# A change to a kernel

A Trainium2 kernel in raw Bass. Each change is traced through the code before it is run; then its result is given, and at the end why.

## The inputs

From the reference program:

~~~python
D_MODEL = 1024
BATCH = 1
SEQ = 512
DEPTH = 1
MIX_WIDTH = D_MODEL
ATT_WIDTH = MIX_WIDTH // 2
RWKV_WIDTH = MIX_WIDTH - ATT_WIDTH
HD_ATT = 64
H_ATT = ATT_WIDTH // HD_ATT
HD_RWKV = 64
H_RWKV = RWKV_WIDTH // HD_RWKV
Q_LORA = 256
KV_LATENT = 128
IDX_HEADS = 8
IDX_DIM = 64
TOPK_MAX = 256
Q_BLOCK = 128
NUM_BUCKETS = 32
MAX_DISTANCE = 128
DECAY_LORA = 64
AAA_LORA = 64
GATE_LORA = 160
GN_EPS = 64e-5
ATT_COLS = Q_LORA + KV_LATENT + IDX_DIM + IDX_HEADS
RWKV_COLS = 3 * RWKV_WIDTH + DECAY_LORA + AAA_LORA + GATE_LORA
IN_COLS = ATT_COLS + RWKV_COLS
D_FF = -(-8 * D_MODEL // 768) * 256
NORM_EPS = 1e-6
DEPTH_2 = 2
CHUNK = 64
RMS_EPS = 1e-6
D_FF_2 = 2816
POOL_WINDOWS = (2, 4, 8, 16)
POOL_GROUP = D_MODEL // 8
POOL_WIDTH = POOL_GROUP * len(POOL_WINDOWS)
FOX_HEADS = 8
FOX_HEAD_DIM = D_MODEL // (2 * FOX_HEADS)
FOX_WIDTH = FOX_HEADS * FOX_HEAD_DIM
AB_IN = POOL_WIDTH + 3 * FOX_WIDTH + FOX_HEADS
AB_MIX = POOL_WIDTH + FOX_WIDTH
MLA_HEADS = 16
MLA_V = 64
def setup_inputs(seed=0):
    out = dict(first_inputs(seed))
    for name, value in second_inputs(seed + 1).items():
        if name != "x":
            out[name + "_2"] = value
    return out
def setup_inputs(seed=0):
    import zlib
    import numpy as np
    out = dict(_drawn_inputs(seed))
    spreads = {}
    factors = {'mix_post_norm': 2.98,
     'ffn_post_norm': 3.696,
     'q_norm': 4.289,
     'kv_norm': 4.446,
     'idx_k_norm': 4.831,
     'w_decay_up': 8.0,
     'a0': 3.581,
     'k_k': 8.0,
     'k_a': 3.007,
     'ln_x_gain': 4.314,
     'ln_x_bias': 8.0,
     'mla_q_norm_2': 8.0,
     'mla_kv_norm_2': 8.0}
    for name, (base, spread) in spreads.items():
        noise = np.random.default_rng([zlib.crc32(name.encode()), seed]).standard_normal(out[name].shape)
        drawn = base * np.exp(spread * noise) if base else spread * noise
        out[name] = __import__('jax').numpy.asarray(drawn.astype(out[name].dtype))
    for name, factor in factors.items():
        out[name] = (out[name] * factor).astype(out[name].dtype)
    return out
~~~

## The kernel

This version passes the check below. Parts that the changes do not touch are left out, as marked.

~~~python
import math
from collections import namedtuple
from contextlib import ExitStack
import numpy as np
import concourse.bass as bass
from concourse import mybir
F32 = mybir.dt.float32
F32R = mybir.dt.float32r
I32 = mybir.dt.int32
ALU = mybir.AluOpType
ACT = mybir.ActivationFunctionType
AX = mybir.AxisListType
P = 128
T = 512
D = 1024
KD = D // P
F = 2816
KF = F // P
HD = 64
TB = T // P
C = 64
# ... lines 22 to 29 left out
WC = 256
# ... lines 31 to 39 left out
ROWS_A = (("ada_b", 48), ("mix_pre_norm", 8), ("c", 8), ("mix_post_norm", 8), ("ffn_pre_norm", 8), ("ffn_post_norm", 8),
          ("q_norm", 2), ("kv_norm", 1), ("w0", 4), ("a0", 4), ("k_k", 4), ("k_a", 4), ("r_k", 4),
          ("ln_x_gain", 4), ("ln_x_bias", 4))
ROWS_B = (("norm_ffn_2", 32), ("norm_mix_2", 16), ("norm_final_2", 8), ("mla_q_norm_2", 2), ("mla_kv_norm_2", 1),
# ... lines 44 to 46 left out
    at, out = base, {}
# ... lines 48 to 51 left out
COL, _end = columns(ROWS_A, 0)
_colb, PAR_W = columns(ROWS_B, P)
COL.update(_colb)
FIRST_ROWS = 3
N_A, N_B, N_1 = (sum(n for _, n in rows) for rows in (ROWS_A, ROWS_B, ROWS_A[:FIRST_ROWS]))
# ... lines 57 to 63 left out
class Plan:
    def __init__(self):
        self.segments, self.order, self.n, self.mark, self.splits = {}, [], 0, 0, 0
    def add(self, name, count, src, marks=2, split=True, frees=None, halves=False):
# ... lines 68 to 74 left out
    def place(self):
        halves = [(r // 2 - 2 * RING, r, None) for r in range(2 * RING)]
        self.slots, self.before, self.parts, self.count, self.half = [], [], [], [], []
        loaded = [0] * 2 * RING
        for s in self.order:
            for c in range(s["count"]):
# ... lines 81 to 83 left out
                half = bool(s["halves"])
# ... lines 85 to 110 left out
class Core:
    def __init__(self, nc, ctx, io, plan):
        self.nc, self.ctx, self.io, self.plan = nc, ctx, io, plan
        sb = lambda name, shape, dt=F32: ctx.enter_context(nc.sbuf_tensor(name, shape, dt))
        sem = lambda name: ctx.enter_context(nc.semaphore(name))
        self.const = sb("const", [P, CONST_W])
        self.par = sb("par", [P, PAR_W])
        self.mod = sb("mod", [P, 48])
        self.coef = sb("coef", [P, 64])
        self.x_squares, self.post_inv, self.next_inv, self.last_pair = (self.coef[:, a:b] for a, b in ((56, 60), (40, 44), (44, 48), (48, 50)))
        self.x = sb("x", [P, KD, T])
        self.h = sb("h", [P, KD, T])
        self.warm = sb("warm", [P, 1])
# ... lines 124 to 126 left out
        self.banks = ctx.enter_context(nc.psum_tensor("bank", [P, 8, 512], F32))
        self.bank = [self.banks[:, i, :] for i in range(8)]
        self.loaded = [sem(f"chunk_loaded{i}") for i in range(2 * RING)]
        self.tiles_done, self.high_done, self.low_done = sem("tiles_done"), sem("high_done"), sem("low_done")
# ... lines 131 to 136 left out
    def k(self, name):
        a, b = CONST[name]
        return self.const[:, a:b]
    def p(self, name, i=0):
        return self.par[:, COL[name] + i:COL[name] + i + 1]
    def keep_clock(self, pe, bank, n):
        for _ in range(n):
            pe.matmul(bank[:, 0:P], self.k("ident"), self.k("ident"), start=True, stop=True)
    def stream(self, sp, upto):
        for n in range(self.issued, min(upto, self.plan.n)):
            for old in self.plan.before[n]:
                o = self.plan.at(old)
                if o["frees"]:
                    sp.wait_ge(*self.released[old])
                elif o["split"]:
                    sp.wait_ge(self.low_done, o["split0"] + old - o["n0"] + 1)
                else:
                    sp.wait_ge(self.tiles_done, self.plan.used(old))
            self.load(sp, n)
        self.issued = max(self.issued, min(upto, self.plan.n))
    def raw(self, n):
        r = self.plan.slots[n]
        return self.ring[:, r // 2, r % 2 * SLOT // 2:SLOT if not self.plan.half[n] else (r % 2 + 1) * SLOT // 2]
    def wait_loaded(self, e, n):
        e.wait_ge(self.loaded[self.plan.slots[n]], self.plan.count[n])
    def load(self, sp, n):
        at = 0
# ... lines 164 to 169 left out
class SumOfSquares:
    def __init__(self, K, st, tag, src, dst, bank):
        self.K, self.src, self.dst, self.bank = K, src, dst, bank
        self.s_sq, self.s_add, self.s_sum = st.sems(f"{tag}_squared", f"{tag}_added", f"{tag}_summed")
    def square(self, k):
        self.K.nc.scalar.activation(self.dst[k], self.src[k], ACT.Square).then_inc(self.s_sq, 1)
# ... lines 176 to 185 left out
        K, d = self.K, self.dst
# ... lines 187 to 194 left out
        K = self.K
        K.nc.scalar.activation(K.warm[:, :], K.k("eps")[:, 0:1], ACT.Sqrt)
class Rstd:
    def __init__(self, K, st, tag, bank, out, width, sums=None):
        self.K, self.bank, self.out, self.width, self.sums = K, bank, out, width, sums
        self.col = st.sb(f"{tag}_root", [P, TB])
        self.value = K.bank[out][:, :]
        self.s_root, self.s_inv, self.s_out = st.sems(f"{tag}_root", f"{tag}_inverse", f"{tag}_spread")
    def root(self, act):
        K = self.K
        if self.sums:
            act.wait_ge(self.sums.s_sum, 1)
        K.nc.scalar.activation(self.col[:, :], K.bank[self.bank][:, 0:TB], ACT.Sqrt, bias=K.k("eps")[:, 0:1],
                               scale=1.0 / self.width).then_inc(self.s_root, 1)
# ... lines 209 to 212 left out
        K = self.K
# ... lines 214 to 222 left out
    def __init__(self, K, st, gain, exact=False):
        self.K, self.gain, self.exact = K, gain, exact
        self.s_sq, self.s_hh, self.s_lo, self.s_acc = st.sems("next_squared", "next_high", "next_low", "next_squares_added")
    def scalar(self, k):
        K = self.K
# ... lines 228 to 232 left out
        K = self.K
# ... lines 234 to 238 left out
        K = self.K
# ... lines 240 to 246 left out
class PostNorm:
    def __init__(self, K, st, coef, acc, sq):
        self.K, self.coef, self.acc, self.sq, self.col = K, coef, acc, sq, st.sb("post_col", [P, TB])
        self.s_sq, self.s_sum, self.s_root, self.s_inv, self.s_spread, self.s_x = st.sems(
            "post_squared", "post_summed", "post_root", "post_inverse", "post_spread", "x")
    def squares(self, act, prev):
        K = self.K
# ... lines 254 to 258 left out
        K = self.K
# ... lines 260 to 274 left out
    def root(self, act):
        K = self.K
# ... lines 277 to 281 left out
    def scale(self, dve, k):
        K = self.K
# ... lines 284 to 288 left out
        K = self.K
        K.nc.vector.tensor_tensor(K.x[:, k, :], K.bank[4 + 2 * (k % 2)][:, :], K.x[:, k, :], ALU.add).then_inc(self.s_x, 1)
class MixSums:
    def __init__(self, K, st, coef, room):
        self.K, self.coef = K, coef
        self.acc, self.sq, self.scaled, self.cross = room[0:3], room[3:5], room[5:7], room[7:9]
        self.s_h, self.s_sq, self.s_cross, self.s_acc, self.s_pair, self.s_own, self.s_sum, self.s_root = st.sems(
            "h", "squared", "crossed", "added", "pair", "own_sums", "sums", "root")
    def scalar(self, n, bank):
        K, act = self.K, self.K.nc.scalar
# ... lines 299 to 307 left out
        K = self.K
# ... lines 309 to 314 left out
        K, c = self.K, self.coef(KD - 1)
# ... lines 316 to 330 left out
        K, last, ones = self.K, (KD - 1) % 2, self.K.k("ones")
# ... lines 332 to 347 left out
    def root(self, act):
        K = self.K
# ... lines 350 to 354 left out
class MixNorm:
    def __init__(self, K, st, coef, gain, shift):
        self.K, self.coef, self.gain, self.shift = K, coef, gain, shift
        self.s_u, self.s_root, self.s_inv, self.s_post, self.s_norm, self.s_h = st.sems(
            "new_squares", "root", "inverse", "post_spread", "norm_spread", "normed")
    def spread(self, pe):
        K = self.K
        for col, bank, s, first in ((K.post_inv, 5, self.s_post, None), (K.next_inv, 7, self.s_norm, self.s_inv)):
# ... lines 363 to 368 left out
        K, v = self.K, self.K.nc.vector
# ... lines 370 to 379 left out
    def root(self, act):
        K = self.K
        act.wait_ge(self.s_u, 1)
        K.nc.scalar.activation(K.next_inv, K.next_inv, ACT.Sqrt, bias=K.k("eps")[:, 0:1], scale=1.0 / D).then_inc(self.s_root, 1)
# ... lines 384 to 387 left out
        K, v = self.K, self.K.nc.vector
# ... lines 389 to 403 left out
    def __init__(self, K, sec, st, first, defer=None, post=None, source=None, mix=None, given=None):
        self.K, self.nc, self.defer, self.source = K, K.nc, defer, source
# ... lines 406 to 426 left out
        self.s_hh, self.s_hl, self.s_hl2 = st.sems("feat_high", "feat_low_even", "feat_low_odd")
    def high(self, act, name, r, words=SLOT):
        K, s = self.K, self.K.plan.segments[name]
# ... lines 430 to 441 left out
        K, s = self.K, self.K.plan.segments[name]
# ... lines 443 to 455 left out
        K, c = self.K, self.nc.scalar.copy
# ... lines 457 to 471 left out
        K = self.K
# ... lines 473 to 480 left out
        K = self.K
# ... lines 482 to 493 left out
        K, source, c = self.K, self.source, self.nc.scalar.copy
# ... lines 495 to 498 left out
        for at, k in enumerate(source.order):
# ... lines 500 to 505 left out
        K, source, v = self.K, self.source, self.nc.vector
        n = self.pieces
        source.make(dve, source.order[0])
        for at, k in enumerate(source.order):
# ... lines 510 to 525 left out
        K, s = self.K, self.K.plan.segments[name]
# ... lines 527 to 540 left out
        K = self.K
# ... lines 542 to 556 left out
        K, v = self.K, self.nc.vector
# ... lines 558 to 582 left out
        K = self.K
# ... lines 584 to 586 left out
        K = self.K
# ... lines 588 to 591 left out
        K = self.K
# ... lines 593 to 602 left out
        K = self.K
# ... lines 604 to 612 left out
    def feature(self, pe, k, wait, cols=slice(0, T)):
# ... lines 614 to 631 left out
    last, n = None, 0
# ... lines 633 to 640 left out
        last = pe.matmul(out, al, bh, start=False, stop=stop and cur is None)
# ... lines 642 to 663 left out
        last = pe.matmul(out, a, b, start=start and n == 0, stop=stop and n == len(pairs) - 1)
    return last
def stage(K, name):
# ... lines 667 to 678 left out
    st.sb = lambda n, shape, dt=F32: st.enter_context(nc.sbuf_tensor(f"{name}_{n}", shape, dt))
# ... lines 680 to 682 left out
    def __init__(self, K, name, hidden=False):
        self.K, self.st, self.parts, self.act = K, stage(K, name), [], None
# ... lines 685 to 742 left out
class Modulation:
    def __init__(self, K, st, name, first, at=0, count=None, rows=(6, 7), turned=5):
        self.K, self.nc, self.name, self.first = K, K.nc, name, first
        self.seg = K.plan.segments[name]
        self.at, self.count, self.rows, self.turned = at, count or self.seg["count"], rows, turned
        self.row = st.sb("row", [P, 2, WC])
        self.zero = st.sb("mod_zero", [P, WC])
        self.s_silu, self.s_row, self.s_turned, self.s_clear = st.sems("silu_c", "row_out", "row_turned", "mod_cleared")
    def begin(self, pe):
        K = self.K
# ... lines 753 to 755 left out
        if self.first == 0:
            pe.wait_ge(self.s_silu, 1)
    def turn(self, pe, r):
        K = self.K
        pe.wait_ge(self.s_row, r - self.at + 1)
        for m in range(2):
            at = self.first + 2 * r + m
            last = pe.matmul(K.bank[self.turned][:, at:at + 1], self.row[:, r % 2, m * P:(m + 1) * P], K.k("ones")[:, 0:1], start=True, stop=True)
        last.then_inc(self.s_turned, 1)
    def chunk(self, pe, r):
        K = self.K
# ... lines 767 to 769 left out
        for half in range(2):
# ... lines 771 to 774 left out
        last.then_inc(K.tiles_done, 1)
# ... lines 776 to 784 left out
    def silu(self):
        K = self.K
        self.nc.scalar.activation(K.coef[:, 0:8], K.par[:, COL["c"]:COL["c"] + 8], ACT.Silu).then_inc(self.s_silu, 1)
    def clear(self):
        self.nc.vector.memset(self.zero[:, :], 0.0).then_inc(self.s_clear, 1)
    def row_out(self, act, r):
        K = self.K
        act.wait_ge(K.tiles_done, self.seg["mark0"] + r + 1)
        self.nc.scalar.activation(self.row[:, r % 2, :], K.bank[self.rows[r % 2]][:, 0:WC], ACT.Copy).then_inc(self.s_row, 1)
    def vector(self, dve):
        K, v, mod, coef = self.K, self.nc.vector, self.K.mod, self.K.coef
        par = lambda name: K.par[:, COL[name]:COL[name] + KD]
# ... lines 797 to 802 left out
class ModulationSums:
    BANK = 6
    def __init__(self, K, st, R, name, first, at, count):
        self.K, self.R, self.nc, self.first = K, R, K.nc, first
        self.seg = K.plan.segments[name]
        self.at, self.count = at, count
        self.row = st.sb("mod_rows", [P, WC])
        self.s_clear, self.s_row, self.s_turned = st.sems("mod_cleared", "mod_row", "mod_turned")
    def clear(self, dve):
        K, R, v = self.K, self.R, self.nc.vector
# ... lines 813 to 817 left out
            v.tensor_tensor(R.sel[:, :], K.k("ident")[:, 0:n], K.k("ident")[:, 32:32 + n], ALU.add)
            for g in (2, 3):
                dve.drain()
                v.tensor_tensor(R.sel[:, :], R.sel[:, :], K.k("ident")[:, 32 * g:32 * g + n], ALU.add)
        v.memset(K.bank[self.BANK][:, 0:WC], 0.0)
        dve.drain()
        v.memset(self.row[:, 0:1], 0.0).then_inc(self.s_clear, 1)
    def chunk(self, pe, r):
        K, n, last_r = self.K, self.seg["n0"] + self.at + r, self.count - 1
# ... lines 827 to 830 left out
        for half in range(2):
            for g in range(4):
                k = 4 * half + g
                last = pe.matmul(K.bank[self.BANK][32 * g:32 * g + self.count, 0:WC], self.R.pad[:, k, last_r - r:last_r - r + self.count],
                                 w[:, k, :], start=r == half == 0, stop=r == last_r and half == 1)
        last.then_inc(K.tiles_done, 1)
    def row_out(self, act):
        act.wait_ge(self.K.tiles_done, self.seg["mark0"] + self.at + self.count)
        self.nc.scalar.copy(self.row[:, :], self.K.bank[self.BANK][:, 0:WC]).then_inc(self.s_row, 1)
    def turn(self, pe):
        pe.wait_ge(self.s_row, 1)
        for m in range(2):
            at = WC + m * self.count
            last = pe.matmul(self.K.bank[self.BANK][:, at:at + self.count], self.row[:, m * P:(m + 1) * P], self.R.sel[:, :], start=True, stop=True)
        last.then_inc(self.s_turned, 1)
    def vector(self, dve):
        K, n = self.K, self.count
# ... lines 848 to 850 left out
        turned = K.bank[self.BANK][:, WC:WC + 2 * n].rearrange("p (m r) -> p r m", r=n)
        return self.nc.vector.tensor_tensor(v(K.mod[:, a:a + 2 * n]), turned, v(K.par[:, a:a + 2 * n]), ALU.add)
    def factors(self):
        K, v, mod, coef = self.K, self.nc.vector, self.K.mod, self.K.coef
        par = lambda name: K.par[:, COL[name]:COL[name] + KD]
        v.tensor_tensor(coef[:, 16:24], mod[:, 16:24], par("mix_post_norm"), ALU.mult)
        v.scalar_tensor_tensor(coef[:, 24:32], mod[:, 32:40], 1.0, par("ffn_pre_norm"), ALU.add, ALU.mult)
        v.tensor_tensor(coef[:, 32:40], mod[:, 40:48], par("ffn_post_norm"), ALU.mult)
class FirstPart:
    GROUPS = KD // 2
    def __init__(self, K, sec, follows, M, sq, wuq, room):
        self.K, self.nc, self.M, self.sq = K, K.nc, M, sq
        st = sec.part("first")
        self.seg = K.plan.segments["mod1"]
        self.split = Split(K, sec, st, follows)
        self.hh, self.hl = self.split.hh, self.split.hl
        self.rows, self.root, self.row = st.sb("rows", [P, 2, P]), st.sb("root", [P, TB]), (M.wa, M.g)
        rkv = M.rkv[:, :, :].rearrange("p a b -> p (a b)")
        self.xin = rkv[:, 0:TB * D].rearrange("p (t n) -> p t n", n=D)
        words = 2 * O_R
        flat = (rkv[:, 8 * T:8 * T + words], rkv[:, 8 * T + D:8 * T + D + words], wuq[:, :, :].rearrange("p a b -> p (a b)")[:, 0:words],
                room[:, 0:2, :].rearrange("p a b -> p (a b)")[:, 0:words])
        self.raw, self.iwt = flat, room[:, :, :].rearrange("p a b -> p (a b)")[0:8, 3 * T + KD * 72:4 * T + KD * 72]
        self.wh, self.wl = ([w[:, 1, j * D:j * D + words] for j in range(2)] for w in (sec.wh, sec.wl))
        self.s_x, self.s_w = [st.sem(f"x_in{t}") for t in range(TB)], [st.sem(f"latent_weights_in{j}") for j in range(self.GROUPS)]
        (self.s_ident, self.s_zero, self.s_rows1, self.s_rows2, self.s_turn1, self.s_turn2, self.s_par, self.s_clear, self.s_silu, self.s_root, self.s_inv,
         self.s_spread) = st.sems("ident", "rows_zero", "first_rows", "late_rows", "first_rows_turned", "late_rows_turned", "par", "mod_cleared", "silu_c",
                                  "root", "inverse", "spread")
        (self.s_xt, self.s_xv, self.s_xa, self.s_row, self.s_turned, self.s_h, self.s_hh, self.s_lo, self.s_wh, self.s_wl, self.s_done, self.s_latent,
         self.s_latent_sq) = st.sems("x_turned", "x_vector", "x_scalar", "mod_row", "mod_turned", "feature", "feature_high", "feature_low", "latent_high",
                                     "latent_low", "rows_multiplied", "latents_out", "latents_squared")
        self.first = None
        sec.add(self)
    def rows_in(self, e, which, group, at, sem):
        n = 0
        for name, cnt in group:
            for dst, src in param_rows(self.K.io, name, cnt, self.rows, which, at):
                e.dma_start(dst, src).then_inc(sem, 16)
                n += 1
            at += cnt
        return n
    def weights_in(self, sp, j):
        w_in = self.K.io["w_in"][0].rearrange("(k p) n -> p k n", p=P)
        sp.dma_start(self.raw[j].rearrange("p (k n) -> p k n", n=O_R), w_in[:, 2 * j:2 * j + 2, 0:O_R]).then_inc(self.s_w[j], 16)
    def sync(self, sp):
        K, io, early = self.K, self.K.io, CONST["freq"][1]
        sp.dma_start(K.const[:, 0:early], io["const"][:, 0:early]).then_inc(self.s_ident, 16)
        K.stream(sp, 2)
# ... lines 899 to 933 stand in the diff
                at = 8 * (m // 2) + 2 * j + m % 2
                last = pe.matmul(K.bank[5][:, at:at + 1], self.row[j % 2][:, m * P:(m + 1) * P], K.k("ones")[:, 0:1], start=True, stop=True)
            last.then_inc(self.s_turned, 1)
        def late_rows():
# ... lines 938 to 944 stand in the diff
            wh, wl = (w[k // 2 % 2].rearrange("p (k n) -> p k n", n=O_R)[:, k % 2, :] for w in (self.wh, self.wl))
            xh, xl = self.hh[:, k, :], self.hl[:, k, :]
# ... lines 947 to 952 stand in the diff
        pe.wait_ge(self.s_zero, 1)
        pe.transpose(K.bank[5][:, 0:N_1], self.rows[0:N_1, 0, :], K.k("ident")[0:N_1, 0:N_1]).then_inc(self.s_turn1, 1)
# ... lines 955 to 989 stand in the diff
            act.wait_ge(self.s_x[t], 16)
            a.activation(K.h[:, 2 * t:2 * t + 2, :].rearrange("p a b -> p (a b)"), self.xin[:, t, :], ACT.Square, accum_out=K.x_squares[:, t:t + 1])
        def row_out(j):
            act.wait_ge(K.tiles_done, self.seg["mark0"] + 2 * j + 2)
# ... lines 994 to 1019 stand in the diff
        self.split.high(act, *self.follow)
        for n, latent in enumerate((self.M.cq[:, 0, :], self.M.cq[:, 1, :], self.M.ckv[:, :], self.M.ik[:, :])):
            act.wait_ge(self.s_latent, n + 1)
# ... lines 1023 to 1034 stand in the diff
            pair = lambda x: x[:, 0:16].rearrange("p (a k) -> p a k", a=2)[:, :, 2 * j:2 * j + 2]
            v.tensor_tensor(pair(mod), pair(K.bank[5]), pair(K.par), ALU.add)
            dve.drain()
            at = COL["mix_pre_norm"] + 2 * j
            v.scalar_tensor_tensor(coef[:, 8 + 2 * j:10 + 2 * j], mod[:, 8 + 2 * j:10 + 2 * j], 1.0, K.par[:, at:at + 2], ALU.add, ALU.mult)
            dve.drain()
        def feature(k):
            v.tensor_scalar(K.h[:, k, :], K.h[:, k, :], coef[:, 8 + k:9 + k], mod[:, k:k + 1], ALU.mult, ALU.add).then_inc(self.s_h, 1)
        def low(k):
            dve.wait_ge(self.s_hh, k + 1)
            v.tensor_tensor(self.hl[:, k, :], K.h[:, k, :], self.hh[:, k, :].bitcast(F32), ALU.subtract).then_inc(self.s_lo, 1)
        def weights_low(j):
            dve.wait_ge(self.s_wh, j + 1)
            v.tensor_tensor(self.wl[j % 2], self.raw[j], self.wh[j % 2].bitcast(F32), ALU.subtract).then_inc(self.s_wl, 1)
        v.memset(self.rows[:, :, :], 0.0).then_inc(self.s_zero, 1)
        for b in (6, 7):
# ... lines 1051 to 1079 stand in the diff
            v.tensor_copy(latent, K.bank[n][:, :]).then_inc(self.s_latent, 1)
        for half in (slice(0, 64), slice(64, P)):
            v.tensor_copy(M.ik[half, :], K.bank[3][0:64, :])
        v.tensor_copy(self.iwt, K.bank[3][64:72, :])
        dve.drain().then_inc(self.s_latent, 1)
    def gpsimd(self, pool):
        pass
THIRDS = (4, 4, 3)
LAG = 3
def ffn_chunk(g, u, d, c):
    t, r = divmod(c, 12)
    ups = 2 * THIRDS[t]
    if r < ups:
        return (g, u)[r % 2][:, :, (r // 2) * WC + 4 * WC * t:(r // 2 + 1) * WC + 4 * WC * t]
    return d[:, 8 * t:8 * t + ups, (r - ups) * WC:(r - ups + 1) * WC]
def ffn_part(K, sec, name, residual, defer=None, ahead=None, exact=False, post=None, sums=None, mix=None):
    nc, plan = K.nc, K.plan
    st = sec.part(name)
    S = Split(K, sec, st, name, defer, post, mix=mix)
    ah, al, g, a = sec.act
    s_raw, s_gate, s_silu, s_act, s_al, s_free, s_sq, s_acc = st.sems("gate_out", "gate_scaled", "silu", "act", "act_low", "out_read", "out_squared", "squares_added")
# ... lines 1101 to 1105 left out
    def sync(sp):
        K.stream(sp, plan.end(name) + RING)
    def tensor(pe):
        two = lambda w, l, k: [(w[:, k, m * P:(m + 1) * P], l[:, k, m * P:(m + 1) * P]) for m in range(2)]
        def first_chunks():
            K.keep_clock(pe, K.bank[0], 10 if mix else 8)
            gate, up = S.chunk(pe, name, 0, WC), None
            for n in range(KD + LAG):
                if mix and n in (2, 3):
                    K.keep_clock(pe, K.bank[2], 7 if n == 2 else 3)
                if n < KD:
                    for last in product3_row(pe, [K.bank[0][:, :], K.bank[1][:, :]], two(*gate, n), S.feature(pe, n, True), n):
                        last.then_inc(K.tiles_done, 1)
                if n >= LAG:
# ... lines 1120 to 1123 left out
                    for last in product3_row(pe, [K.bank[2][:, :], K.bank[3][:, :]], two(*up, k), S.feature(pe, k, False), k):
                        last.then_inc(K.tiles_done, 1)
# ... lines 1126 to 1128 left out
        for t, c0, i0, steps in thirds:
            for p in range(steps):
                for which in range(2):
# ... lines 1132 to 1137 left out
                    elif i >= 2:
                        pe.wait_ge(s_act if which else s_gate if defer else s_silu, i)
                    for last_m in product3_two(pe, [K.bank[2 * which + m][:, :] for m in range(2)],
                                               [(two(wh, wl, k), lambda k=k: S.feature(pe, k, c == 0)) for k in range(KD)]):
                        last_m.then_inc(K.tiles_done, 1)
# ... lines 1143 to 1147 left out
            for d in range(4):
# ... lines 1149 to 1151 left out
                for last_m in product3_two(pe, [K.bank[4 + 2 * (d % 2) + m][:, :] for m in range(2)],
                                           [(two(wh, wl, f), lambda f=f: hidden(f, d == 0)) for f in range(nf)]):
                    last_m.then_inc(K.tiles_done, 1)
    def scalar(act):
# ... lines 1156 to 1162 left out
        for t, c0, i0, steps in thirds:
            for r in range(2 * steps + 4):
                c = c0 + r
                if c == 0:
                    for m in range(2 if post else 0):
                        act.wait_ge(K.tiles_done, plan.tile(name, c, m))
# ... lines 1169 to 1176 left out
                if r < 2 * steps and r % 2 == 0:
                    for m in range(2):
                        i = i0 + r + m
                        if defer:
                            act.wait_ge(s_gate, i + 1)
                            nc.scalar.activation(g[:, m, :], g[:, m, :], ACT.Silu).then_inc(s_silu, 1)
                        else:
                            act.wait_ge(K.tiles_done, plan.tile(name, c, m))
                            if i >= 2:
                                act.wait_ge(s_act, i - 1)
                            nc.scalar.activation(g[:, m, :], K.bank[m][:, :], ACT.Silu).then_inc(s_silu, 1)
# ... lines 1188 to 1199 left out
    def vector(dve):
# ... lines 1201 to 1205 left out
        for t, c0, i0, steps in thirds:
            for r in range(2 * steps + 4):
# ... lines 1208 to 1216 left out
                if r >= 2 * steps:
# ... lines 1218 to 1221 left out
                    for m in range(2):
                        to = (K.x if residual else K.h)[:, 2 * d + m, :]
                        bank = K.bank[4 + 2 * (d % 2) + m][:, :]
                        dve.wait_ge(K.tiles_done, plan.tile(name, c, m))
# ... lines 1226 to 1430 left out
def finish_part(K, sec, gain):
# ... lines 1432 to 1434 left out
    s_h, s_sq, s_sum, s_root, s_inv, s_t, s_cv, s_ca, s_d = st.sems(
# ... lines 1436 to 1470 left out
    def tensor(pe):
        def turn(n, ks):
            half, t = pieces[n]
            for k in ks:
                last = pe.transpose(K.bank[4 * half + t][:, (k % 4) * P:(k % 4) * P + P], h[k][:, t * P:(t + 1) * P], K.k("ident"))
            return last
# ... lines 1477 to 1505 left out
def in_proj_stage(K, M, room, wuq, wiq):
# ... lines 1507 to 1631 left out
    def helper(e, t, bank):
        seg, j, m, _, _, shape, _, _ = tiles[t]
# ... lines 1634 to 1638 left out
        nc.scalar.activation(box["part"][0:shape[0], t % 2, 1:T + 1], bank[0:shape[0], :], ACT.Copy,
                             scale=K.p("mu_rkv", mus[t])[0:shape[0], :]).then_inc(box["part_done"], 1)
# ... lines 1641 to 1667 left out
def dsa_front_stage(K, A, M, y):
    nc, io = K.nc, K.io
    with stage(K, "front") as st:
# ... lines 1671 to 1677 left out
        wg, wg2, root = st.sb("wg", [P, 512]), st.sb("wg2", [32, 512]), st.sb("root", [P, 4, 8])
# ... lines 1679 to 1681 left out
        s_gate_in, s_rk, s_mean, s_centred, s_sum, s_bonus, s_sq, s_var, s_root, s_inv, s_spread, s_done = st.sems(
# ... lines 1683 to 1717 left out
        with nc.Block() as block:
# ... lines 1719 to 1810 left out
            def _(act):
# ... lines 1812 to 1816 left out
                def square(p):
                    act.wait_ge(s_centred, p + 1)
                    nc.scalar.activation(sq[:, p, :], y[:, 4 + p, :], ACT.Square).then_inc(s_sq, 1)
# ... lines 1820 to 1830 left out
                nc.scalar.activation(root[:, :, :].rearrange("p a b -> p (a b)"), K.banks.rearrange("p b n -> p (b n)")[:, 0:1024:32], ACT.Sqrt, bias=K.k("eps")[:, 1:2],
                                     scale=1.0 / HD).then_inc(s_root, 1)
# ... lines 1833 to 2029 left out
def mixer1(K, coef):
    nc = K.nc
    with ExitStack() as st:
        sb = lambda n, shape: st.enter_context(nc.sbuf_tensor(n, shape, F32))
# ... lines 2034 to 2157 left out
def turn_blocks(K, pe, bank, x):
    for c in range(NCH):
        cols = slice(c * C, (c + 1) * C)
# ... lines 2161 to 2163 left out
def products_of_round():
    order = ["T0", "T1", "TT0.1", "TT1.1", "NR0", "NR1", "X0.1", "X1.1"]
    behind = {1: ("at0",), 2: ("at1",), 3: (), 4: ("KK0",), 5: ("kht1", "KK1")}
    turned = {1: (), 2: ("bht0",), 3: ("bht1",), 4: ("kht0",)}
# ... lines 2168 to 2183 left out
def rwkv_round_stage(K, M, A, R, rnd, y, loads):
# ... lines 2185 to 2188 left out
    with stage(K, f"rwkv{rnd}") as st:
        root, oka = st.sb("root", [P, 2, 8]), st.sb("oka", [P, 2])
        S = st.sb("state", [P, 2, 2, HD])
        s_lora, s_sig, s_kk, s_sq, s_norm, s_root, s_inv, s_spread, s_scan, s_exp, s_grow, s_ready, s_late, s_v, s_vt = st.sems(
# ... lines 2193 to 2196 left out
        mod = ModulationSums(K, st, R, "mod3", 16, 8 * rnd, 8)
# ... lines 2198 to 2567 left out
def rwkv(K, M, A, y, loads):
    nc = K.nc
    with ExitStack() as st:
        sb = lambda n, shape: st.enter_context(nc.sbuf_tensor(n, shape, F32))
        R = Bag()
# ... lines 2573 to 2709 left out
def mixer2(K, gain):
    nc = K.nc
    with ExitStack() as st:
        sb = lambda n, shape: st.enter_context(nc.sbuf_tensor(n, shape, F32))
# ... lines 2714 to 2724 left out
        attention_stage(K, "fox", 8, HD, lambda h, i: B.q[r(h), h // 2, i * P:(i + 1) * P], lambda h, w: B.k[r(h), h // 2, 0:w],
                        lambda h, s: B.v[:, s, h * 64:(h + 1) * 64], 64, lambda h, i: y[:, 4 + h // 2, i * P:(i + 1) * P],
                        bias=lambda h, i: B.mask[:, 384 - i * P:384 - i * P + (i + 1) * P],
                        decay=lambda h, i, w: (B.fq[d(h), h // 2, i * P:(i + 1) * P], B.fk[d(h), 0:w]))
ROPE = 32
QK = 96
# ... lines 2731 to 2739 left out
GROUPS = (4, 4, 4, 4, 6)
# ... lines 2741 to 2891 left out
class Dense:
# ... lines 2893 to 2900 left out
    def operand(self, name, k):
# ... lines 2902 to 2905 left out
        row, half = {"b11": (k, 0), "b21": (4 + k, 0), "b22": (4 + k, 1)}[name]
# ... lines 2907 to 2913 left out
class NextOperands:
# ... lines 2915 to 2923 left out
    def square(self, n):
        K, k = self.K, n // 2 + 4 * (n % 2)
        if n >= 3:
            self.nc.scalar.wait_ge(self.s_acc, n - 2)
        self.nc.scalar.activation(K.h[:, 0 if n == 0 else 1 + n % 2, :], K.x[:, k, :], ACT.Square).then_inc(self.s_sq, 1)
# ... lines 2929 to 3041 left out
    def root(self, act):
# ... lines 3043 to 3058 left out
def out_blocks(K, sec, name, gain):
    nc, plan, B = K.nc, K.plan, sec.blocks
    st = sec.part(name)
    seg = plan.segments[name]
# ... lines 3063 to 3065 left out
    s_hh, s_hl, s_free = st.sems("source_high", "source_low", "added")
    nxt = NextOperands(K, st, sec, gain)
    steps = {4: 0, 5: 1, 8: 2, 9: 3, 10: 4, 12: 5, 14: 6}
    hh, hl = ([x[:, k, :] for k in range(KD)] for x in (sec.act_hi, sec.act_lo))
# ... lines 3070 to 3118 left out
class PostOperands(NextOperands):
# ... lines 3120 to 3127 left out
    def post_scalar(self, act, B):
# ... lines 3129 to 3131 left out
        for i in range(self.ITEMS):
            B.high(act, i)
            if i == 3:
                act.wait_ge(self.s_post_sum, 1)
                self.nc.scalar.activation(self.post_col[:, :], K.bank[4][:, 0:T:P], ACT.Sqrt, bias=K.k("eps")[:, 0:1],
                                          scale=1.0 / D).then_inc(self.s_post_root, 1)
# ... lines 3138 to 3236 left out
def ffn_blocks(K, sec, name, ahead, operands=False, exact=False, plain_tiles=PLAIN):
# ... lines 3238 to 3243 left out
    s_b, s_c, s_e1, s_u2, s_e3, s_e4, s_gate, s_silu, s_e5, s_act, s_ah, s_al, s_free = st.sems(
# ... lines 3245 to 3447 left out
def mla_in_blocks(K, sec, R, gain):
# ... lines 3449 to 3461 left out
    wr, pos_i, ang, turn = narrow(R.ckv[:, :]), R.kr[:, :].bitcast(I32), R.cos[:, :], R.sin[:, :]
# ... lines 3463 to 3676 left out
def mla_tensors(K, ctx):
    sb = lambda n, shape: ctx.enter_context(K.nc.sbuf_tensor(n, shape, F32))
# ... lines 3679 to 3843 left out
~~~

## The check

Each version is built for the chip and then run in the instruction-level simulator with its race detector on. The run must end, and the outputs must be finite and agree with the reference within bounds. A version can fail by a data race, a semaphore race, a deadlock, NaN or inf, wrong values, a read of memory that it has not written, or a refusal by the build. The simulator fills memory that was never written with NaN and refuses most reads of bytes that still belong to an earlier tile.

## Change 1, to the kernel above

~~~diff
--- before.py
+++ after.py
@@ -899,35 +899,34 @@
         for t in range(TB):
             sp.dma_start(self.xin[:, t, :], io["x"][0, t * P:(t + 1) * P, :]).then_inc(self.s_x[t], 16)
         self.weights_in(sp, 0)
-        K.stream(sp, 4)
-        self.weights_in(sp, 1)
-        sp.wait_ge(self.s_zero, 1)
-        self.n_late = self.rows_in(sp, 0, ROWS_A[FIRST_ROWS:], N_1, self.s_rows2) + self.rows_in(sp, 1, ROWS_B, 0, self.s_rows2)
-        K.stream(sp, 6)
-        self.weights_in(sp, 2)
-        K.stream(sp, 8)
-        self.weights_in(sp, 3)
+        for j in range(1, self.GROUPS):
+            K.stream(sp, 2 * j + 1)
+            self.weights_in(sp, j)
+            K.stream(sp, 2 * j + 2)
+            if j == 2:
+                sp.wait_ge(self.s_zero, 1)
+                self.n_late = len(ROWS_A[FIRST_ROWS:]) + self.rows_in(sp, 1, ROWS_B, 0, self.s_rows2)
         sp.dma_start(K.const[:, early:CONST_W], io["const"][:, early:CONST_W]).then_inc(K.const_in, 16)
     def tensor(self, pe):
         K = self.K
         def turn_x(k, t):
-            return pe.transpose(K.bank[k % 4][:, t * P:(t + 1) * P], self.xin[:, t, k * P:(k + 1) * P], K.k("ident"))
+            at = k // 4 * 2 * P + t % 2 * P
+            return pe.transpose(K.bank[k % 4][:, at:at + P], self.xin[:, t, k * P:(k + 1) * P], K.k("ident"))
         def spread():
             pe.wait_ge(self.s_inv, 1)
             for b in range(TB):
                 last = pe.matmul(K.bank[4][:, b * P:(b + 1) * P], self.root[:, b:b + 1].broadcast_to([P, P]), K.k("ident"), start=True, stop=True)
             last.then_inc(self.s_spread, 1)
-        def modulation(j):
-            for c in range(2):
-                n = self.seg["n0"] + 2 * j + c
-                K.wait_loaded(pe, n)
-                w = K.raw(n).rearrange("p (k n) -> p k n", n=WC)
-                for half in range(2):
-                    for g in range(4):
-                        k = 4 * half + g
-                        last = pe.matmul(K.bank[6 + j % 2][32 * g:32 * g + 1, c * WC:(c + 1) * WC], K.coef[:, k:k + 1], w[:, k, :],
-                                         start=half == 0, stop=half == 1)
-                last.then_inc(K.tiles_done, 1)
+        def modulation(j, c):
+            n = self.seg["n0"] + 2 * j + c
+            K.wait_loaded(pe, n)
+            w = K.raw(n).rearrange("p (k n) -> p k n", n=WC)
+            for half in range(2):
+                for g in range(4):
+                    k = 4 * half + g
+                    last = pe.matmul(K.bank[6 + j % 2][32 * g:32 * g + 1, c * WC:(c + 1) * WC], K.coef[:, k:k + 1], w[:, k, :],
+                                     start=half == 0, stop=half == 1)
+            last.then_inc(K.tiles_done, 1)
         def turn(j):
             pe.wait_ge(self.s_row, j + 1)
             for m in range(4):
@@ -938,7 +937,7 @@
             pe.wait_ge(self.s_rows2, 16 * self.n_late)
             pe.transpose(K.bank[4][:, P:P + N_A], self.rows[0:N_A, 0, :], K.k("ident")[0:N_A, 0:N_A])
             pe.transpose(K.bank[4][:, 2 * P:2 * P + N_B], self.rows[0:N_B, 1, :], K.k("ident")[0:N_B, 0:N_B]).then_inc(self.s_turn2, 1)
-        def row(k):
+        def row(k, turned=None):
             if k % 2 == 0:
                 pe.wait_ge(self.s_wl, k // 2 + 1)
             pe.wait_ge(self.s_lo, k + 1)
@@ -947,6 +946,8 @@
             for p, (w, x) in enumerate(((wh, xh), (wh, xl), (wl, xh))):
                 for m, (a, n) in enumerate(LATENT):
                     last = pe.matmul(K.bank[m][0:n, :], w[:, a:a + n], x, start=k == 0 and p == 0, stop=k == KD - 1 and p == 2)
+                if p == 1 and turned:
+                    turn(turned)
             last.then_inc(self.s_done, 1)
         pe.wait_ge(self.s_ident, 16)
         pe.wait_ge(self.s_rows1, 16 * FIRST_ROWS)
@@ -955,35 +956,42 @@
         pe.wait_ge(self.s_par, 1)
         pe.wait_ge(self.s_clear, 2)
         pe.wait_ge(self.s_silu, 1)
-        modulation(0)
-        for t in range(TB):
-            pe.wait_ge(self.s_x[t], 16)
-            for k in range(4):
-                last = turn_x(k, t)
-                if t == TB - 1:
-                    last.then_inc(self.s_xt, 1)
-            if t == 0:
+        modulation(0, 0)
+        modulation(0, 1)
+        for half in range(2):
+            for t in range(2):
+                pe.wait_ge(self.s_x[2 * half + t], 16)
+                for b in range(4):
+                    if half and t == 0:
+                        pe.wait_ge(self.s_xv, b + 1)
+                    turn_x(b, 2 * half + t)
+                    last = turn_x(b + 4, 2 * half + t)
+                    if t == 1:
+                        last.then_inc(self.s_xt, 1)
+            if half == 0:
                 turn(0)
-        for k in range(4, KD):
-            pe.wait_ge(self.s_xv, k - 3)
-            for t in range(TB):
-                last = turn_x(k, t)
-            last.then_inc(self.s_xt, 1)
+        K.keep_clock(pe, K.bank[5][:, P:T], 4)
         spread()
-        pe.wait_ge(self.s_xv, KD - 2)
+        modulation(1, 0)
+        pe.wait_ge(self.s_xv, 6)
         pe.wait_ge(self.s_xa, 2)
-        K.keep_clock(pe, K.bank[3], 8)
-        for j in range(self.GROUPS):
-            row(2 * j)
-            if j == 0:
-                modulation(1)
-            if j + 1 < self.GROUPS:
-                turn(j + 1)
-            row(2 * j + 1)
-            if j == 1:
-                late_rows()
-            if j + 2 < self.GROUPS:
-                modulation(j + 2)
+        row(0)
+        modulation(1, 1)
+        row(1, 1)
+        modulation(2, 0)
+        row(2)
+        modulation(2, 1)
+        row(3, 2)
+        modulation(3, 0)
+        row(4)
+        modulation(3, 1)
+        late_rows()
+        row(5, 3)
+        row(6)
+        row(7)
+    def halves_out(self, b, half):
+        K, cols = self.K, slice(half * 2 * P, (half + 1) * 2 * P)
+        return K.x[:, b:b + 5:4, cols], K.bank[b][:, :].rearrange("p (a n) -> p a n", a=2)
     def scalar(self, act):
         K, a = self.K, self.nc.scalar
         def square(t):
@@ -994,26 +1002,36 @@
             if j >= 2:
                 act.wait_ge(self.s_turned, j - 1)
             a.copy(self.row[j % 2][:, :], K.bank[6 + j % 2][:, :]).then_inc(self.s_row, 1)
-        act.wait_ge(self.s_zero, 1)
-        self.rows_in(act, 0, ROWS_A[:FIRST_ROWS], 0, self.s_rows1)
-        act.wait_ge(self.s_par, 1)
-        a.activation(K.coef[:, 0:8], K.par[:, COL["c"]:COL["c"] + 8], ACT.Silu).then_inc(self.s_silu, 1)
-        a.activation(K.warm[:, :], K.k("eps")[:, 0:1], ACT.Sqrt)
-        row_out(0)
-        for t in range(TB):
-            square(t)
-        act.drain()
-        a.activation(self.root[:, :], K.x_squares, ACT.Sqrt, bias=K.k("eps")[:, 0:1], scale=1.0 / D).then_inc(self.s_root, 1)
-        for k in (4, 5):
-            act.wait_ge(self.s_xt, k + 1)
-            a.copy(K.x[:, k, :], K.bank[k % 4][:, :]).then_inc(self.s_xa, 1)
-        for j in range(self.GROUPS):
-            if j:
-                row_out(j)
+        def x_out(b):
+            act.wait_ge(self.s_xt, 4 + b + 1)
+            a.copy(*self.halves_out(b, 1)).then_inc(self.s_xa, 1)
+        def weights_high(j):
             act.wait_ge(self.s_w[j], 16)
             if j >= 2:
                 act.wait_ge(self.s_done, 2 * j - 2)
             a.copy(self.wh[j % 2], self.raw[j]).then_inc(self.s_wh, 1)
+        act.wait_ge(self.s_zero, 1)
+        self.rows_in(act, 0, ROWS_A[:FIRST_ROWS], 0, self.s_rows1)
+        self.rows_in(act, 0, ROWS_A[FIRST_ROWS:], N_1, self.s_rows2)
+        act.wait_ge(self.s_par, 1)
+        a.activation(K.coef[:, 0:8], K.par[:, COL["c"]:COL["c"] + 8], ACT.Silu).then_inc(self.s_silu, 1)
+        a.activation(K.warm[:, :], K.k("eps")[:, 0:1], ACT.Sqrt)
+        square(0)
+        square(1)
+        row_out(0)
+        square(2)
+        square(3)
+        act.drain()
+        a.activation(self.root[:, :], K.x_squares, ACT.Sqrt, bias=K.k("eps")[:, 0:1], scale=1.0 / D).then_inc(self.s_root, 1)
+        x_out(2)
+        weights_high(0)
+        x_out(3)
+        for k in (0, 1):
+            act.wait_ge(self.s_h, k + 1)
+            a.activation(self.hh[:, k, :], K.h[:, k, :], ACT.Identity, bias=K.mod[:, k:k + 1]).then_inc(self.s_hh, 1)
+        for j in range(1, self.GROUPS):
+            weights_high(j)
+            row_out(j)
             for k in (2 * j, 2 * j + 1):
                 act.wait_ge(self.s_h, k + 1)
                 a.copy(self.hh[:, k, :], K.h[:, k, :]).then_inc(self.s_hh, 1)
@@ -1023,12 +1041,10 @@
             a.activation(self.sq[n], latent, ACT.Square).then_inc(self.s_latent_sq, 1)
     def vector(self, dve):
         K, v, M, mod, coef = self.K, self.nc.vector, self.M, self.K.mod, self.K.coef
-        def x_out(k):
-            dve.wait_ge(self.s_xt, k + 1)
-            v.tensor_copy(K.x[:, k, :], K.bank[k % 4][:, :]).then_inc(self.s_xv, 1)
+        def x_out(b, half):
+            dve.wait_ge(self.s_xt, 4 * half + b + 1)
+            v.tensor_copy(*self.halves_out(b, half)).then_inc(self.s_xv, 1)
         def normed(k):
-            if k in (4, 5):
-                dve.wait_ge(self.s_xa, k - 3)
             v.tensor_tensor(K.h[:, k, :], K.x[:, k, :], K.bank[4][:, :], ALU.mult)
         def modulation(j):
             dve.wait_ge(self.s_turned, j + 1)
@@ -1051,29 +1067,34 @@
             v.memset(K.bank[b][:, :], 0.0).then_inc(self.s_clear, 1)
         dve.wait_ge(self.s_turn1, 1)
         v.tensor_copy(K.par[:, 0:N_1], K.bank[5][:, 0:N_1]).then_inc(self.s_par, 1)
-        for k in range(4):
-            x_out(k)
+        for b in range(4):
+            x_out(b, 0)
+        modulation(0)
+        x_out(0, 1)
         dve.wait_ge(self.s_root, 1)
         v.reciprocal(self.root[:, :], self.root[:, :]).then_inc(self.s_inv, 1)
-        for k in (6, 7):
-            x_out(k)
+        x_out(1, 1)
+        weights_low(0)
         dve.wait_ge(self.s_spread, 1)
-        for k in range(2):
+        for k in (0, 1):
+            v.scalar_tensor_tensor(K.h[:, k, :], K.x[:, k, :], coef[:, 8 + k:9 + k], K.bank[4][:, :], ALU.mult, ALU.mult).then_inc(self.s_h, 1)
+        for k in (0, 1):
+            dve.wait_ge(self.s_hh, k + 1)
+            v.scalar_tensor_tensor(self.hl[:, k, :], K.h[:, k, :], mod[:, k:k + 1], self.hh[:, k, :].bitcast(F32), ALU.add,
+                                   ALU.subtract).then_inc(self.s_lo, 1)
+        dve.wait_ge(self.s_xa, 2)
+        for k in range(2, KD):
             normed(k)
-        for j in range(self.GROUPS):
+        for j in range(1, self.GROUPS):
+            weights_low(j)
             modulation(j)
             feature(2 * j)
             feature(2 * j + 1)
-            weights_low(j)
             low(2 * j)
             low(2 * j + 1)
-            if j == 0:
-                for k in range(2, KD):
-                    normed(k)
-            if j == 2:
-                dve.wait_ge(self.s_turn2, 1)
-                v.tensor_copy(K.par[:, N_1:N_A], K.bank[4][:, P + N_1:P + N_A])
-                v.tensor_copy(K.par[:, P:P + N_B], K.bank[4][:, 2 * P:2 * P + N_B])
+        dve.wait_ge(self.s_turn2, 1)
+        v.tensor_copy(K.par[:, N_1:N_A], K.bank[4][:, P + N_1:P + N_A])
+        v.tensor_copy(K.par[:, P:P + N_B], K.bank[4][:, 2 * P:2 * P + N_B])
         self.split.low(dve, *self.follow)
         dve.wait_ge(self.s_done, KD)
         for n, latent in enumerate((M.cq[:, 0, :], M.cq[:, 1, :], M.ckv[:, :])):
~~~

### Trace

1. Hunks in order.
- `sync`: chunk and weight loads interleave. The late `ROWS_A` DMAs leave SP, and `n_late` becomes `len(...)` plus the `ROWS_B` count.
- `turn_x`: each of banks 0..3 holds two k values by half of T. `modulation(j, c)` handles one chunk.
- `row(k, turned)`: `turn` moves inside `row`.
- PE main: new loop, `keep_clock` on bank 5 columns 128:256, and new interleaving.
- `scalar`: `x_out(b)`, `weights_high`, `Identity` with bias `K.mod` for k 0 and 1, and late rows DMAs.
- `vector`: `x_out(b, half)`, earlier `modulation(0)`, fused features 0 and 1, and the par copy moved behind the loop.

2. Layout. For k=b, t=0,1 go to columns 0:256; for k=b+4 they go to 256:512. `halves_out(3, 1)` gives `K.x[:, 3:8:4, 256:512]`, which is k 3 and 7, shape [128,2,256]. The bank view is [128,2,256] as well. Values match, and both engines may read PSUM and write SBUF.

3. Transposes. Half 0, t=1 raises `s_xt` to 1..4. Half 1, t=0 waits `s_xv` 1..4, so bank b is read before it is rewritten. `s_xt` then reaches 5..8. DVE takes 5 and 6, ACT takes 7 and 8. `row(0)` comes behind `s_xv` 6 and `s_xa` 2, so banks 0..3 are free by then.

4. Late rows. ACT and SP both increment `s_rows2`, but the wait asks for the full sum. Does each late `ROWS_A` name make one DMA? `param_rows` is left out; the three first names do, by `16 * FIRST_ROWS`. The ACT DMAs follow `s_zero`, and the rows from `N_1` on are disjoint from those that the first transpose reads. SP's own `ROWS_B` DMAs also follow `s_zero`.

5. Could it deadlock?
- `turn(0)` needs `s_row` 1. ACT `row_out(0)` needs x tiles 0, 1 and tiles_done +2, both earlier.
- `row(1, 1)` turns at `s_row` 2. `row_out(1)` needs tiles +4, given by `modulation(1, 1)` before it.
- `row(3, 2)`: `weights_high(2)` needs `s_done` 2 and `row_out(2)` needs tiles +6, both issued before `row(3)`.
- `row(5, 3)`: `weights_high(3)` needs `s_done` 4, and tiles +8 come from `modulation(3, 1)`.
- DVE `modulation(1)` needs `s_turned` 2, and `row(1)` needs only `s_lo` 2, from the fused pair.
Every wait is met.

6. Banks 6 and 7. `modulation(2, 0)` overwrites bank 6 after `turn(1)` saw `s_row` 2, so `row_out(0)` is over. `modulation(3, 0)` overwrites bank 7 after the same wait and `turn(2)`. These are ordered. For `wl[0]`, `weights_low(2)` waits `s_wh` 3, which ACT gives after `s_done` 2.

7. Fused features. h = x·coef·rstd, hh = h + mod, and hl = (h + mod) − hh, which is the old value. `K.mod` is drained inside `modulation(0)` before `s_h`, so ACT reads it ordered. The hl reads of `K.h` follow `s_hh`, itself after `s_h`. The squares in `K.h` finish before `s_root`, and so before the fused writes.

8. Bank 5 and `keep_clock`. Does anything order `K.keep_clock(pe, K.bank[5][:, P:T], 4)` with DVE's `v.tensor_tensor(pair(mod), pair(K.bank[5]), ...)` of `modulation(0)`? DVE issues that read after `x_out(3, 0)`, the fourth `s_xv`. PE's last DVE wait before `keep_clock` is `s_xv` 4, and `s_inv`, which would cover the read, is waited only in `spread()`, afterwards. So PE may write bank 5, all quadrants, while DVE reads columns 0:16 of it. The bytes are disjoint, but the Trainium skill's PSUM page says that a different address in the same bank and quadrant still collides. In the version before, `turn(j + 1)` followed `row(2j)`, which waited `s_lo` behind that read, and `keep_clock` used bank 3 after its readers. In likely timing the small DVE read runs during PE's remaining transposes, but nothing enforces that.

9. `K.x` on DVE. `x_out(1, 1)` writes `K.x[:, 1, 256:512]`, and the fused op for k=1 reads `K.x[:, 1, :]`. What lies between? `weights_low(0)` waits `s_wh` 1, which ACT gives after `s_xt` 7, with no `s_xv`. Then `s_spread` is waited, given by PE after `s_inv`; the reciprocal stands before `x_out(1, 1)`. PE's `s_xv` 6 wait stands after `spread()`. No drain intervenes. So no semaphore covers this read after write; only two DVE ops stand between. The skill's Vector page says the per-op DRAIN does not make a same-engine read after write safe, though it measured that one intervening op removes the stale read. In the old order `normed(0)` and `normed(1)` read tiles covered by `s_xv` 4 through PE and `s_spread`.

10. For k=0, `x_out(0, 1)` precedes the reciprocal, whose `s_inv` leads to `s_spread`; in-order completion covers it. Tiles 2, 3, 6, 7 have `s_xa` 2. Tiles 4 and 5 are read after the `s_hh` waits, which come from `s_h` behind the writes.

11. Bank 4. `late_rows` follows `row(4)`, hence `s_lo` 5, behind all `normed` reads. The par copy now follows `low(7)`. `row(7)` no longer orders the next part's bank 4 writes after it; `self.split.low` follows the copy on DVE, but the next part's first products are left out. `modulation(3)` reads only first-row columns of par.

12. Weighing. Values, counts and waits for progress hold. Two unordered pairs remain: the `K.x` tile 1 write and read on DVE with neither drain nor semaphore, and bank 5 written by `keep_clock` beside the DVE read. The first in program order is bank 5; both are data races in kind. The doubt is whether the detector counts disjoint columns of a bank, and a DVE pair at distance three. The forecast is a data race.

Verdict before the run: it fails with a data race (chance of passing: 36 in 100).

### Result

The version failed with a data race.

~~~text
PsumBankConflict: PSUM bank conflict (core 0): PE WRITE(bank) and the earlier DVE READ(bank) both use PSUM bank 5, partitions 0-31, and nothing orders them: the earlier instruction is DVE instruction #9 and engine PE is only synchronized with DVE instructions through #8.
Prior Instruction I-995 : DVE TensorTensor wait:S[first_mod_turned]>=1 out=[dt.float32@mod_set:[[48, 128], [8, 2], [1, 2]]] in=[dt.float32@bank_set+2560:[[4096, 128], [8, 2], [1, 2]], dt.float32@par_set:[[208, 128], [8, 2], [1, 2]]] op=AluOpType.add 
Current Instruction I-187 :  PE Matmult out=[dt.float32@bank_set+2688:[[4096, 128], [1, 128]]] in=[dt.float32@const_set:[[1798, 128], [1, 128]], dt.float32@const_set:[[1798, 128], [1, 128]]] start_tensor_calc=True stop_tensor_calc=True tile_size=(128, 128) tile_position=(0, 0) 
~~~

## Trying a fix

Step 8: PE I-187, `keep_clock` on bank 5, meets DVE #9, I-995, the bank-5 read of `modulation(0)`; PE knows DVE only through #8. Bank 4 has no printed reader before `s_spread`, so it suits. Step 9's `K.x` pair gets a drain as well.

~~~diff
--- before.py
+++ after.py
@@ -971,5 +971,5 @@
             if half == 0:
                 turn(0)
-        K.keep_clock(pe, K.bank[5][:, P:T], 4)
+        K.keep_clock(pe, K.bank[4], 4)
         spread()
         modulation(1, 0)
@@ -1077,4 +1077,5 @@
         weights_low(0)
         dve.wait_ge(self.s_spread, 1)
+        dve.drain()
         for k in (0, 1):
             v.scalar_tensor_tensor(K.h[:, k, :], K.x[:, k, :], coef[:, 8 + k:9 + k], K.bank[4][:, :], ALU.mult, ALU.mult).then_inc(self.s_h, 1)
~~~

The dummy products no longer touch bank 5, and `spread()` overwrites their bank 4 columns in PE queue order before DVE reads them. The drain puts `x_out(1, 1)` ahead of the fused read of tile 1. No count or allocation changes, and the four dummy products still precede the `s_inv` wait. The remaining risk is a hidden fault: the bank 4 copy into `K.par` beside the next part's first products, or the DMA count of the late rows. Chance of passing: 77 in 100.

The patched version passed the check.

The run confirms that with bank 4 and the drain the check finds no fault, but not on a chip. The bank change cures the reported conflict and keeps the clock products ahead of the `s_inv` wait. The drain, not tested alone, orders step 9's pair and also holds back the fused product for k 0, already ordered; issuing `x_out(1, 1)` before the reciprocal would let `s_inv` and `s_spread` cover that pair.

## Why change 1 failed

The rule comes from the Trainium skill's PSUM page: TensorE and VectorE may not access one bank × 32-partition quadrant at once, even at disjoint columns. Where such accesses overlap on a chip, that page measured `PSUM_COLLISION`, status 1004 and wrong data for colliding reads; whether these overlap in time was not run. Before the change, `keep_clock` wrote bank 3 after `s_xv` 6 and `s_xa` 2, behind all of that bank's transpose reads.

The trace in hindsight. Step 8 decided it, and its order of events holds. One detail there is false: "reads columns 0:16 of it". The `pair` slice takes columns 0, 1, 8 and 9, as the message's `[8, 2], [1, 2]` shows. The finding is unaffected.

The result settles step 12's doubt whether disjoint columns of one bank count: they do. It does not settle whether the check would report step 9's pair, since the failing run stopped at bank 5 and the patched version has a drain between the two. A version with only the bank changed was not run.

Step 4 leaned on the left-out `param_rows`, and step 11 left the next part's first products open. The patched version changes neither and passed, so neither failed the check.

To carry over. When clock-keeping or other dummy matmuls move to a new place or PSUM bank, list every ScalarE and VectorE access, in any column, to the quadrants of that bank that they write. What PE has already waited for must cover each engine's last access before them, and each access after them must wait until they are done.
